# A change to a kernel

A Trainium2 kernel in raw Bass. Each change is traced through the code before it is run; then its result is given, and at the end why.

## The inputs

From the reference program:

~~~python
D_MODEL = 1024
BATCH = 1
SEQ = 1024
DEPTH = 1
PLE_DIM = 256
MLA_HEADS = 8
QK_NOPE = 64
QK_ROPE = 32
V_HEAD = 64
Q_LORA = 384
KV_LORA = 256
ROPE_THETA = 10000.0
Q_BLOCK = 128
SSM_WIDTH = 512
SSM_GROUP = 16
SSM_GROUPS = SSM_WIDTH // SSM_GROUP
SSM_STATE = 64
DT_MIN = 1e-3
DT_MAX = 1e-1
D_FF = 2816
LN_EPS = 1e-5
RMS_EPS = 1e-6
ALPHA = (2.0 * DEPTH) ** 0.25
BETA = (8.0 * DEPTH) ** -0.25
MLA_WIDTH = MLA_HEADS * V_HEAD
SPLIT_POINTS = (Q_LORA,
                Q_LORA + KV_LORA,
                Q_LORA + KV_LORA + QK_ROPE,
                Q_LORA + KV_LORA + QK_ROPE + SSM_WIDTH,
                Q_LORA + KV_LORA + QK_ROPE + SSM_WIDTH + D_MODEL)
IN_COLS = Q_LORA + KV_LORA + QK_ROPE + SSM_WIDTH + 2 * D_MODEL
_first_inputs = first_inputs
_narrow_inputs = first_inputs
CTX_LEN = 256
GRID_W = 64
N_MIXERS = 4
BRANCH_W = D_MODEL // 2
MIX_W = N_MIXERS * BRANCH_W
HEAD_DIM = 64
N_HEADS_A = BRANCH_W // HEAD_DIM
A_CONV = 4
RG_C = 8.0
B_CONV = 3
def setup_inputs(seed=0):
    out = dict(first_inputs(seed))
    for name, value in second_inputs(seed + 1).items():
        if name != "x":
            out[name + "_2"] = value
    return out
def setup_inputs(seed=0):
    import zlib
    import numpy as np
    out = dict(_drawn_inputs(seed))
    spreads = {}
    factors = {'ctx_2': 64.0,
     'c_ctx_2': 64.0,
     'mod_b_2': 8.0,
     'norm_g_2': 8.0,
     'a_wr_2': 64.0,
     'a_br_2': 64.0,
     'a_wi_2': 52.696,
     'a_bi_2': 64.0,
     'a_lam_2': 40.088,
     'b_conv_2': 3.737,
     'c_conv_2': 25.252,
     'c_ln_g_2': 200.0,
     'c_ln_b_2': 200.0,
     'c_pw_2': 7.765,
     'c_pw_b_2': 200.0,
     'd_w_2': 4.682,
     'd_b_2': 200.0,
     'd_scale_2': 31.169,
     'a_conv_2': 8.0}
    for name, (base, spread) in spreads.items():
        noise = np.random.default_rng([zlib.crc32(name.encode()), seed]).standard_normal(out[name].shape)
        drawn = base * np.exp(spread * noise) if base else spread * noise
        out[name] = __import__('jax').numpy.asarray(drawn.astype(out[name].dtype))
    for name, factor in factors.items():
        out[name] = (out[name] * factor).astype(out[name].dtype)
    return out
~~~

## The kernel

This version passes the check below. Parts that the changes do not touch are left out, as marked.

~~~python
import itertools
import numpy as np
import concourse.bass as bass
from concourse import mybir
from concourse.alu_op_type import AluOpType as ALU
F32 = mybir.dt.float32
F32R = mybir.dt.float32r
I32 = mybir.dt.int32
ACT = mybir.ActivationFunctionType
AX = mybir.AxisListType
ALPHA = 2.0 ** 0.25
LN_EPS = 1e-5
# ... lines 13 to 15 left out
NSPLIT, NHS, NTMP = 5, 5, 5
KB = 1024
LNS = ("ln1", "ln2", "ln3", "ln4")
# ... lines 19 to 23 left out
SUMMED = ("ln1", 1), ("ln2", 0), ("ln2", 1), ("ln3", 1), ("ln4", 0)
STATES = (((1, 0), (1, 1)), ((0, 0), (1, 2), (0, 1)), ((1, 3), (0, 2), (1, 4)), ((0, 3), (1, 5), (0, 4)),
          ((1, 6), (0, 5), (1, 7)), ((0, 6), (0, 7)))
# ... lines 27 to 33 stand in the diff
        out.append(("m6", n))
        if n == 2:
            out.append(("down", 0))
        out += [("m5", n), ("m7", n)]
# ... lines 38 to 47 stand in the diff
def hid_slot(f):
    return f % 2 if f < 20 else f - 17
class Signal:
    def __init__(self, sem, step):
        self.sem, self.step, self.n, self.at, self.strict = sem, step, 0, {}, False
    def inc(self, *event):
        self.n += self.step
        self.at[event] = self.n
        return self.sem, self.step
    def same(self, *event):
        self.at[event] = self.n
# ... lines 59 to 63 left out
    def wait_ge(self, *events):
        for sem, value in events:
            if value > self.seen.get(sem.name, 0):
                self.seen[sem.name] = value
                self.do.wait_ge(sem, value)
class Silent:
    def wait_ge(self, *a, **k):
        return self
# ... lines 72 to 74 left out
class Ring:
    def __init__(self, n):
        self.n, self.at, self.ends, self.slot, self.before = n, 0, {}, {}, {}
    def resize(self, n):
        at = self.at % self.n
        self.at, self.n = at if at < n else 0, n
    def restart(self):
        self.at, self.ends = 0, {}
    def take(self, use, *ends):
        i = self.at % self.n
        self.at += 1
        self.slot[use], self.before[use] = i, self.ends.get(i, ())
        self.ends[i] = ends
        return i
    def skip(self):
        self.at += 1
    def free(self, use):
        return [sig(*event) for sig, *event in self.before.get(use, ())]
class Form:
    def __init__(self, kind, loads, piece):
        self.kind, self.loads, self.piece = kind, loads, piece
        self.places, self.before, self.raws = (), [], []
    def column(self):
        return 512 * (self.places[0] % 2) if self.kind != "split" else 0
    def slot(self):
        return self.places[0] // 2
def lay_out(entries):
    forms, order, at, lying, base = [], [0, 1, 2, 3, 4], 0, {}, None
    ring, turn = (), 0
# ... lines 104 to 110 stand in the diff
            ring, turn = [2 * k + i for k in base[:3] for i in range(2)], 0
        if zone == "ring":
# ... lines 113 to 115 left out
        elif zone == "first":
            k = base[len([x for x in entries[:u] if x[1] == "first" and x[2][0] >= loads[0] - 3 and x[2][0] < loads[0]])]
            f.places = (2 * k, 2 * k + 1)
        elif zone == "ahead":
            f.places = (2 * base[4] + piece,)
        elif zone == "turning":
            f.places = (ring[turn % 6],)
            turn += 1
# ... lines 124 to 136 left out
        f.before = sorted({lying[p] for p in f.places if p in lying})
        for p in f.places:
            lying[p] = u
    ends = {}
    for u, f in enumerate(forms):
        for n in f.loads if f.kind not in ("s2", "s4") else ():
            ends[n] = u
    slots, held, earlier = {}, {}, {}
    for u, f in enumerate(forms):
        for n in f.loads:
            if n in slots:
                continue
            some = range(4) if entries[u][1] in ("turning", "ahead") else range(3)
            k = min(some, key=lambda k: (ends[held[k]] if k in held else -1, k))
            slots[n] = k
            if k in held:
                earlier[n] = held[k]
                assert ends[held[k]] < u
# ... lines 155 to 161 stand in the diff
        self.forms, self.taken, self.halved, self.left = forms, 0, 0, set()
        self.limit = len(forms)
    def take(self):
        self.taken += 1
        return self.taken - 1
    def next_half(self):
        while self.halved < self.limit:
            f = self.forms[self.halved]
# ... lines 170 to 176 stand in the diff
    return slice(512 * h, 512 * h + 512)
def group3(out, pairs, first=True, last=True):
# ... lines 179 to 182 left out
def build(nc, t, plan):
    base = -(-nc.sbuf_base // 64) * 64
    forms, raw_slots, raw_earlier, raw_ends = lay_out(plan)
# ... lines 186 to 190 left out
    mm = signal("matmul_done", 1)
    ac = signal("activation_done", 1)
    ve = signal("vector_done", 1)
    po = signal("pool_done", 1)
    w_hi = signal("weight_hi_done", 1)
    w_lo = signal("weight_lo_done", 1)
    def dma(name):
        return signal("dma_" + name, 16)
    def at(name, kb, shape, dt):
        return nc.alloc_sbuf_tensor_at(name, shape, dt, offset=base + int(kb * KB))
    def scratch(name, shape):
        return nc.dram_tensor(name, shape, F32).ap()
    PS = nc.alloc_psum_tensor("PS", [128, 8, 512], F32)
# ... lines 204 to 209 left out
    ident = at("ident", 52, [128, 128], F32)
    ones = at("ones", 52.5, [128, 128], F32)
# ... lines 212 to 214 left out
    X = at("X", 56, [128, 8, 1024], F32)
    XS = at("XS", 88, [128, 2, 8, 1024], F32R)
# ... lines 217 to 223 stand in the diff
    scri = at("scri", 179, [128, 32], I32)
    LAM = at("LAM", 179.125, [128, 3, 32], F32)
# ... lines 226 to 235 left out
    S = at("S", 56, [128, 32, 2, 128], F32)
# ... lines 237 to 280 left out
    CV = at("CV", 152, [128, 4, 1024], F32)
# ... lines 282 to 285 left out
    CNT = at("CNT", 206, [128, 4, 80], F32)
    RW = at("RW", 168, [128, 6, 1024], F32)
# ... lines 288 to 294 stand in the diff
    AB = COLB[:, 152:184]
    MC = COLB[:, 184:312].rearrange("p (g a b) -> p g a b", a=2, b=2)
# ... lines 297 to 303 left out
    sum_at, sum_free, sum_old = {}, {}, {}
    s2_before, s4_before = [], []
# ... lines 306 to 318 stand in the diff
        T1[name] = (u, at(f"T1h_{name}", a, [128, 4, 512], F32R), at(f"T1l_{name}", b, [128, 4, 512], F32R),
                    at(f"T1f_{name}", b, [128, 4, 512], F32))
    def col(name, j=0, n=1):
        o = t["coloff"][name] + j
        return COL[:, o:o + n]
    def blk(u, c, w=128):
        k, o = forms[u].slot(), forms[u].column() + c
        return WS[:, k, 0, o:o + w], WS[:, k, 1, o:o + w]
    def tile_in(n, c=0, w=1024):
        return RAW[:, raw_slots[n], c:c + w] if raw_slots[n] < 3 else RAWX[:, c:c + w]
    def raw(u, c=0, w=1024):
        return tile_in(forms[u].loads[0], c, w)
# ... lines 331 to 343 left out
    def loaded(u):
        return [landed(n) for n in forms[u].loads]
# ... lines 346 to 356 left out
    def bank(*use):
        return PS[:, banks.slot.get(use, 0), :]
# ... lines 359 to 411 left out
    def tensor(e):
# ... lines 413 to 418 left out
        def mms(items):
            for out, l, r, first, last in items:
                done = d.matmul(out, l, r, start=first, stop=last)
            return done
        def trs(items):
            for out, x, idn in items:
                done = d.transpose(out, x, idn)
            return done
        def release(u):
            w.left.add(u)
            mm.same("unit", u)
        def product8(u, h, use, tag, pair=xs_pair, beside=False, within=False):
            if h == 1 and not beside:
                flush()
            e.wait_ge(w_hi(u), w_lo(u), *banks.free(use))
# ... lines 434 to 441 left out
        def product(u, c, n, x_hi, x_lo, h, use, *ready):
            e.wait_ge(w_hi(u), w_lo(u), *banks.free(use), *ready)
            mms(group3(bank(*use), [(blk(u, c + 128 * k), (x_hi[:, k, half(h)], x_lo[:, k, half(h)]))
                                    for k in range(n)])).then_inc(*mm.inc(*use))
        def square_sum(name, h, n, src, width=512):
            use = ("sq", name, h)
            banks.take(use, (ac, "rs", name, h))
            e.wait_ge(ve("ones"), *banks.free(use))
            for k in range(n):
                e.wait_ge(ac("sq", name, h, k))
                mms([(bank(*use)[:, 0:width], ones[:], src(k), k == 0, k == n - 1)]).then_inc(*mm.inc("sq", name, h, k))
        def norm(name, h):
            mean, var = (name, "mean", h), (name, "var", h)
            banks.take(mean, (ve, name, "mean", h))
            e.wait_ge(ve("ones"), ve(name, "sum", 7, h), *banks.free(mean))
            mms([(bank(*mean), ones[:], HELD[:, h, :], True, True)]).then_inc(*mm.inc(*mean))
            banks.take(var, (ac, "rs", name, h))
            yield
            if (name, h) in SUMMED:
                yield
                e.wait_ge(ve(name, "sqs", 7, h), *banks.free(var))
                mms([(bank(*var), ones[:], squares(name, 0, h), True, True)]).then_inc(*mm.inc(name, "var", 7, h))
            else:
                e.wait_ge(*banks.free(var))
                for k in range(8):
# ... lines 467 to 469 left out
                    mms([(bank(*var), ones[:], squares(name, k, h), k == 0, k == 7)]).then_inc(*mm.inc(name, "var", k, h))
# ... lines 471 to 473 left out
        def merge_norm(h):
            mean, var = ("ln2", "mean", h), ("ln2", "var", h)
            banks.take(mean, (ve, "ln2", "mean", h))
            e.wait_ge(ve("ones"), ve("ln2", "sum", 7, h), *banks.free(mean))
            mms([(bank(*mean), ones[:], HELD[:, h, :], True, True)]).then_inc(*mm.inc(*mean))
# ... lines 479 to 481 left out
            mms([(bank(*var), ones[:], squares("ln2", 0, h), True, True)]).then_inc(*mm.inc("ln2", "var", 7, h))
            yield
# ... lines 484 to 503 stand in the diff
            t1, turned_rows = T1[name][0], {"m6": "T2", "m5": "T1", "m7": "T3", "m4": "T4"}
# ... lines 505 to 519 left out
            def m_step(what, n):
                u, use = w.take(), (name, what, n)
                banks.take(use, m_done(*use))
                e.wait_ge(w_hi(u), w_lo(u), *banks.free(use))
                if n == 2 and what in turned_rows:
                    e.wait_ge(ac(name, turned_rows[what], 3), ve(name, turned_rows[what], 3))
                mms(group3(bank(*use), [(blk(u, 128 * k), (rows[what](0, k), rows[what](1, k))) for k in range(4)])).then_inc(
# ... lines 527 to 530 left out
            def down_one(g, m, h, parts):
# ... lines 532 to 534 left out
                for u, _ in parts:
                    e.wait_ge(w_hi(u), w_lo(u))
                for f in fs:
                    e.wait_ge(ac(name, "hs", f, h), ve(name, "hs", f, h))
                mms(group3(bank(*use), [(blk(u, c), (HS[:, hid_slot(f), 0, half(h)], HS[:, hid_slot(f), 1, half(h)]))
# ... lines 540 to 548 left out
            for what, n in steps:
                if what == "down":
                    if n == 0:
# ... lines 552 to 558 stand in the diff
            def last_parts(m):
# ... lines 560 to 567 stand in the diff
                hook()
                if m % 2:
# ... lines 570 to 572 left out
        def latents():
            us = {i: w.take() for i in (1, 2, 0, 3, 4, 5)}
            for n, (i, h) in enumerate(LATENTS):
# ... lines 576 to 579 left out
                e.wait_ge(w_hi(us[i]), w_lo(us[i]), *banks.free(use))
                for k in range(8):
                    if k == 4 and n in (1, 2, 3):
                        hook()
                    e.wait_ge(ac("xs", "ln1", k, h), ve("xs", "ln1", k, h))
# ... lines 585 to 592 left out
        def u_rows():
            us = [w.take() for _ in range(4)]
            for p in range(2):
# ... lines 596 to 598 left out
                for j, u in enumerate(us):
                    e.wait_ge(w_hi(u), w_lo(u))
                    for k in (2 * j, 2 * j + 1):
                        for h in range(2):
                            e.wait_ge(ac("xs", "ln1", k, h), ve("xs", "ln1", k, h))
                    for s in rows:
# ... lines 605 to 610 left out
                        mms(group3(bank("ub", s), pairs, first=j == 0, last=j == 3)).then_inc(*mm.inc("ub", j, s))
# ... lines 612 to 643 left out
        def bt_turn(c):
            for i in range(2):
# ... lines 646 to 648 left out
                trs([(bank(*use)[:, 128 * j:128 * j + 128], BT[:, 4 * c + 2 * i + j // 2, j % 2].rearrange("p s c -> p (s c)"),
                      ident[:]) for j in range(4)]).then_inc(*mm.inc(*use))
# ... lines 651 to 719 left out
        def gate_products():
            parts = state_inputs()
            for i in range(16):
# ... lines 723 to 726 left out
                for h in range(2):
                    use = (("ga", "gb")[i % 2], i // 2, h)
                    banks.take(use, (ac, *use))
                    e.wait_ge(w_hi(u), w_lo(u), *banks.free(use))
# ... lines 731 to 746 left out
        def context_rows():
            for ct in range(4):
                u, use = w.take(), ("vk", ct)
                banks.take(use, (ac, *use))
                e.wait_ge(*loaded(u), ac("cxh", 7), *banks.free(use))
                mms(group(bank(*use)[:, 0:256], [(raw(u, 128 * k, 128), CX[:, k, :]) for k in range(8)])).then_inc(*mm.inc(*use))
                release(u)
        def context_gates():
            for ct in range(4):
                for n in range(2):
                    for q in range(2):
# ... lines 758 to 760 left out
                        mms([(bank(*use)[:, 0:256], GWC[:, ct, 2 * n + q, :], KX[n][:, ct], True, True)]).then_inc(*mm.inc(*use))
# ... lines 762 to 769 left out
        def attention():
# ... lines 771 to 823 left out
            def turn(n):
# ... lines 825 to 901 left out
        def embed():
# ... lines 903 to 905 left out
            for n, (m, h) in enumerate(EMBED):
# ... lines 907 to 917 left out
                e.wait_ge(w_hi(up_), w_lo(up_), ve("pes", 1, h), *banks.free(use2))
                mms(group3(bank(*use2), [(blk(up_, 256 * (m % 4) + 128 * k), pes(k, h)) for k in range(2)])).then_inc(
# ... lines 920 to 931 left out
        def gates(n, ct):
            for s in range(2):
                for q in range(2):
# ... lines 935 to 937 left out
                    mms([(bank(*use), GW[:, 2 * n + q, :], XC[n][:, half(s)], True, True)]).then_inc(*mm.inc(*use))
        def first_planes():
# ... lines 940 to 942 left out
            for h in range(2):
                if h:
                    banks.skip()
                for i, (u, (name, sig, end)) in enumerate(zip(us, names)):
                    use = (name, 0, h)
                    banks.take(use, (sig, end, 0, h))
                    e.wait_ge(w_hi(u), w_lo(u), *banks.free(use))
# ... lines 950 to 959 left out
        def mixer():
            for ct in range(4):
# ... lines 962 to 974 left out
                for h in range(2):
# ... lines 976 to 978 left out
                    mms([(bank(*use), GW[:, 4, :], DV[:, half(h)], True, True)]).then_inc(*mm.inc(*use))
# ... lines 980 to 982 left out
        def c_norm():
            def mean(h):
                use = ("cm", h)
                banks.take(use, (ve, *use))
                e.wait_ge(ve("ones"), ve("cvs", 3, h), *banks.free(use))
                mms([(bank(*use), ones[:], HELD[:, h, :], True, True)]).then_inc(*mm.inc(*use))
            def squared(h):
# ... lines 990 to 992 left out
                mms([(bank(*use), ones[:], tmp("sq", "c", h, 0), True, True)]).then_inc(*mm.inc("sq", "c", h, 3))
# ... lines 994 to 999 left out
        def outputs():
# ... lines 1001 to 1043 left out
            for m in range(4, 8):
# ... lines 1045 to 1048 left out
                e.wait_ge(w_hi(u), w_lo(u), *banks.free(use))
                mms(group3(bank(*use), [(blk(u, c + 128 * k), (AC[:, 0, k, half(1)], AC[:, 1, k, half(1)]))
                                        for k in range(4)], last=False))
                mms(group3(bank(*use), [(blk(us[m // 2], c + 128 * k), xs_pair(k, 1)) for k in range(4)], first=False)).then_inc(
# ... lines 1053 to 1059 left out
            for p in (1, 2):
                for m in range(4):
                    use, u = ("co", m, 1, p), us[m // 2]
                    banks.take(use, (ve, *use))
                    e.wait_ge(w_hi(u), w_lo(u), *banks.free(use))
                    mms(group3(bank(*use)[:, 0:256], [(blk(u, 512 * (m % 2) + 128 * k), (XS[:, 0, k, out_part(p)], XS[:, 1, k, out_part(p)]))
# ... lines 1066 to 1069 left out
        def row_squares(p):
# ... lines 1071 to 1074 left out
            done = mms([(out, ones[:], held_part(p), True, p == 0)])
            if p:
                e.wait_ge(ac("sq", "out", p, 3))
# ... lines 1078 to 1085 stand in the diff
        square_sum("cx", 0, 8, lambda k: tmp("sq", "cx", k // 2)[:, 256 * (k % 2):256 * (k % 2) + 256], width=256)
        glu()
# ... lines 1088 to 1096 left out
        ffn("ln3", "ln2", False)
# ... lines 1098 to 1100 left out
    def scalar(e):
        d, w, side = e.do, Units(forms), iter(())
        def act(out, x, f, bias=0.0, scale=1.0):
            return d.activation(out, x, f, bias=bias, scale=scale)
# ... lines 1105 to 1114 left out
        def halves():
            while (u := w.next_half()) is not None:
                k, o = forms[u].slot(), forms[u].column()
                e.wait_ge(*loaded(u), *summed(u), *[mm("unit", p) for p in forms[u].before])
                act(WS[:, k, 0, o:o + width(u)], source(u), ACT.Copy).then_inc(*w_hi.inc(u))
        def release(*us):
            w.left.update(us)
            halves()
# ... lines 1123 to 1136 left out
        def norm(name, h, dead, to_xs=True):
# ... lines 1138 to 1147 left out
            for k in range(8 if to_xs else 0):
# ... lines 1149 to 1151 left out
                act(XS[:, 0, k, half(h)], X[:, k, half(h)], ACT.Identity, bias=col(name + "_b", k)).then_inc(
# ... lines 1153 to 1156 left out
        def ffn(name, with_mod):
# ... lines 1158 to 1182 left out
            def turned(what, hi, lo):
                for k in range(4):
                    e.wait_ge(ve(name, what + "f", k), *old_rows(name))
# ... lines 1186 to 1200 stand in the diff
                    hook()
                silu(fi, 0)
# ... lines 1203 to 1208 left out
            turned("T2", lambda k: T2[:, 0, k], lambda k: T2f[:, 1, k])
            high(0, 1)
            release(*us[0])
            turned("T4", lambda k: T4[:, 0, k], lambda k: T4f[:, 1, k])
            silu(1, 1)
            high(1, 1)
            release(*us[1])
# ... lines 1216 to 1223 stand in the diff
                        w.take()
                        turned("T1", lambda k: t1h[:, k], lambda k: t1f[:, k])
                        turned("T3", lambda k: XS[:, 0, k, half(1)], lambda k: XSf[:, 1, k, half(1)])
                    for _ in range(4):
                        release(w.take())
                    continue
# ... lines 1230 to 1235 left out
                elif what == "m6":
# ... lines 1237 to 1265 left out
        def latents():
            us = {i: w.take() for i in (1, 2, 0, 3, 4, 5)}
            def copy(n):
                i, h = LATENTS[n]
                e.wait_ge(mm("lat", i, h), mm("ln1", "dn", LAST, 7, 1))
# ... lines 1271 to 1273 left out
            def biased(h):
                for k in range(8):
                    x = X[:, k, half(h)]
                    e.wait_ge(ve("xs", "ln1", k, h), ac("xs", "ln1", k, h))
                    act(x, x, ACT.Identity, bias=col("ln1_b", k)).then_inc(*ac.inc("x1", k, h))
# ... lines 1279 to 1667 left out
        def gates(n, ct):
# ... lines 1669 to 1684 left out
            act(XC[n][:], RG[:], ACT.Identity, bias=ones[:, 0:1], scale=-1.0).then_inc(*ac.inc("gv2", ct, n))
# ... lines 1686 to 1695 left out
        def mixer():
            for ct in range(4):
# ... lines 1698 to 1701 left out
                def first_taps():
                    for n in range(2):
                        e.wait_ge(ac("va", ct, 1), *([ve("y2", ct - 1)] if ct else spilled() + [ve("pad", "va")]))
                        act(XC[n][:], VA[:, 3 * n:3 * n + 1024], ACT.Copy, scale=col("a_conv", 16 * n + ct)).then_inc(
# ... lines 1706 to 1786 left out
        def c_norm():
# ... lines 1788 to 1793 left out
            def scaled(h):
                for k in range(4):
                    x = CV[:, k, half(h)]
                    e.wait_ge(ve("cy", h, k))
                    act(x, x, ACT.Silu, bias=col("c_ln_b", k)).then_inc(*ac.inc("cs", h, k))
# ... lines 1799 to 1811 left out
        def outputs():
# ... lines 1813 to 1839 left out
            def square(m, p, *added, cols=None):
# ... lines 1841 to 1849 left out
                act(X[:, m, c], X[:, m, c], ACT.Copy, scale=col("final_g", m)).then_inc(*ac.inc("fg", m, p))
# ... lines 1851 to 1874 left out
        halves()
# ... lines 1876 to 1882 stand in the diff
        gate_products()
# ... lines 1884 to 1888 left out
        ffn("ln3", False)
# ... lines 1890 to 1892 left out
    def vector(e):
        d, w, side = e.do, Units(forms), iter(())
        x_at = {}
        def tt(out, a, b, op):
            return d.tensor_tensor(out, a, b, op)
# ... lines 1898 to 1901 left out
        def stt(out, a, s, b, op0, op1):
            return d.scalar_tensor_tensor(out=out, in0=a, scalar=s, in1=b, op0=op0, op1=op1)
# ... lines 1904 to 1915 left out
        def sums(u1, u3):
            a11, a12 = (tile_in(u1, 512 * i, 512) for i in range(2))
            a21, a22 = (tile_in(u3, 512 * i, 512) for i in range(2))
            e.wait_ge(landed(u1), landed(u3), *[w_lo(u) for u in sum_free[u1]], *sum_old[u1])
# ... lines 1920 to 1925 left out
        def halves():
            while (u := w.next_half()) is not None:
# ... lines 1928 to 1931 left out
                e.wait_ge(w_hi(u))
                tt(WS[:, k, 1, o:o + width(u)], source(u), WS[:, k, 0, o:o + width(u)].bitcast(F32), ALU.subtract).then_inc(
                    *w_lo.inc(u))
        def release(*us):
            w.left.update(us)
            halves()
        def low(out, x, x_hi):
            return tt(out, x, x_hi.bitcast(F32), ALU.subtract)
# ... lines 1940 to 1950 left out
        def norm(name, h, src, ready, to_xs=True):
# ... lines 1952 to 1968 left out
            def part(k):
# ... lines 1970 to 1972 left out
            for k in range(8):
                x = X[:, k, half(h)]
                e.wait_ge(ve("rs", name, h), ac(name, "sq", 7, h))
                scaled = stt(x, x, col(name + "_g", k), s, ALU.mult, ALU.mult)
                if to_xs:
                    scaled.then_inc(*ve.inc(name, "y", k, h))
                    if k % 4:
                        part(k - 1)
                    if k % 4 == 3:
                        part(k)
                else:
                    scaled.then_inc(*ve.inc(name, "y0", k, h))
# ... lines 1985 to 1997 stand in the diff
            def x_now(k, h):
                return ve(name, "dn", LAST, k, h)
            def times(fi, h):
                use1, use2 = (name, "s1", fi, h), (name, "s2", fi, h)
                e.wait_ge(ac(name, "silu", fi, h), mm(name, "up3", fi, h), *tmps.free(use2))
                stt(tmp(*use2), tmp(*use1), 0.5, bank(name, "up3", fi, h), ALU.mult, ALU.mult).then_inc(*ve.inc(name, "mul", fi, h))
            def low_rows(fi, h, use2):
                e.wait_ge(ac(name, "hs", fi, h), ve(name, "mul", fi, h))
                low(HS[:, hid_slot(fi), 1, half(h)], tmp(*use2), HS[:, hid_slot(fi), 0, half(h)]).then_inc(*ve.inc(name, "hs", fi, h))
# ... lines 2007 to 2034 left out
            def mul(n, h):
                x = tmp(name, "t2" if h else "t1", n)
                e.wait_ge(ac(name, "silu", n, h), ve(name, "c22" if h else "c21", n))
                stt(x, x, 0.5, tmp(name, "t4" if h else "t3", n), ALU.mult, ALU.mult).then_inc(*ve.inc(name, "mul", n, h))
# ... lines 2039 to 2043 left out
            def rows_24():
# ... lines 2045 to 2049 left out
                for k in range(4):
# ... lines 2051 to 2054 left out
                    else:
                        stt(out, x, col(tag + "_b", k + 4), out, ALU.add, ALU.subtract).then_inc(*ve.inc(name, "T2f", k))
                for k in range(4):
# ... lines 2058 to 2061 left out
                    else:
                        stt(out, x, col(tag + "_b", k + 4), T2f[:, 1, k], ALU.add, ALU.subtract).then_inc(*ve.inc(name, "T4f", k))
            def rows_13():
                e.wait_ge(mm(name, "up3", 1, 1), *[mm("unit", p) for p in forms[t1].before])
# ... lines 2066 to 2068 left out
                for k in range(4):
# ... lines 2070 to 2072 left out
                    else:
                        e.wait_ge(ve("db"))
                        stt(out, a, DB[:, k:k + 1], b, ALU.add, ALU.subtract).then_inc(*ve.inc(name, "T3f", k))
# ... lines 2076 to 2086 stand in the diff
                if (m, h) in x_at:
                    e.wait_ge(ve(*x_at[m, h]))
                if g == 0:
                    stt(x, x, ALPHA, bank(*use), ALU.mult, ALU.add).then_inc(*ve.inc(*use))
                elif g == 1 and tag != "x":
                    j = 8 * LNS.index(tag) + m
                    stt(x, bank(*use), AB[:, j:j + 1], x, ALU.add, ALU.add).then_inc(*ve.inc(*use))
# ... lines 2094 to 2107 left out
            for k in range(4):
                turned("T2", k, T2[:, 0, k], T2[:, 1, k], T2f[:, 1, k])
            low_rows(0, 1, (name, "s2", 0, 1))
            release(*us[0])
            for k in range(4):
                turned("T4", k, T4[:, 0, k], T4[:, 1, k], T4f[:, 1, k])
# ... lines 2114 to 2117 left out
            for what, n in product_steps(with_mod):
                for f in late_22:
                    c22(f)
# ... lines 2121 to 2126 stand in the diff
                        w.take()
                        rows_13()
                    for i in range(4):
                        u = w.take()
                        for m in (2 * i, 2 * i + 1):
                            for h in range(2):
                                if n == 0 and i < 2:
                                    if i == 0:
                                        k = 2 * m + h
                                        turned("T1", k, T1[name][1][:, k], t1l[:, k], t1f[:, k])
                                    else:
                                        k = 2 * m + h - 4
                                        turned("T3", k, XS[:, 0, k, half(1)], XS[:, 1, k, half(1)], XSf[:, 1, k, half(1)])
# ... lines 2140 to 2154 left out
                elif what == "m4":
                    c21(n)
                    mul(n, 0)
                elif what == "m3":
# ... lines 2159 to 2164 left out
            for f in late:
                m_low(f, 1)
# ... lines 2167 to 2174 stand in the diff
                down_one(LAST, m, 1)
                norm_add(name, m, 1, X, x_now, held(1))
# ... lines 2177 to 2184 left out
        def latents():
# ... lines 2186 to 2189 left out
            def normal(name, i0, n, h):
                scale = tmp("rs", name, h)
                rstd(name, h, scale)
                for k in range(n):
                    x = LAT[:, i0 + k, half(h)]
                    e.wait_ge(ve("rs", name, h))
                    stt(x, x, col(name + "_norm_g", k), scale, ALU.mult, ALU.mult).then_inc(*ve.inc("lat", name, k, h))
# ... lines 2197 to 2215 left out
        def powers_of(name, out, src, dg, powers, part, shape, negative=False):
# ... lines 2217 to 2220 left out
            tt(out, s_[0], p_[part], ALU.mult).then_inc(*ve.inc(name, part, 0))
            tt(tb, s_[1], p_[1 - part], ALU.mult).then_inc(*ve.inc(name, part, 1))
            e.wait_ge(ve(name, part, 1))
            if negative and part:
                stt(out, out, -1.0, tb, ALU.mult, ALU.subtract).then_inc(*ve.inc(name, part, 2))
            else:
                tt(out, out, tb, ALU.add if part else ALU.subtract).then_inc(*ve.inc(name, part, 2))
            e.wait_ge(ve(name, part, 2))
# ... lines 2229 to 2247 left out
        def direct_tap(c):
            tb = TB[0:16, 0:128].rearrange("p (g k) -> p g k", g=8)
            e.wait_ge(dma("d")("d"))
            tt(tb, ident[0:16, 0:16].unsqueeze(1).to_broadcast([16, 8, 16]),
               DM[0:16, 8 * c:8 * c + 8].unsqueeze(2).to_broadcast([16, 8, 16]), ALU.mult).then_inc(*ve.inc("tpd0", c))
# ... lines 2253 to 2256 left out
        def u_rows():
            us = [w.take() for _ in range(4)]
            e.wait_ge(ve("mt", 5), ve("ssm_end"))
            for v in range(2):
                stt(GC[:, v, :], SC_[:, :, v], 1.0, col("norm_g", 0, 8), ALU.add, ALU.mult).then_inc(*ve.inc("gc", v))
# ... lines 2262 to 2280 left out
        def ssm_steps():
# ... lines 2282 to 2340 left out
            e.wait_ge(ve("ln1", "y", 7, 1), ve("xs", "ln1", 7, 1))
# ... lines 2342 to 2727 left out
        def h_rows(h):
            def part(k):
# ... lines 2730 to 2871 left out
        def mixer():
            for ct in range(4):
# ... lines 2874 to 2898 left out
                cv, taps = CV[:, ct, :], iter(range(31))
# ... lines 2900 to 2948 left out
                for h in range(2):
                    e.wait_ge(mm("dw", ct, h), *tmps.free(("dh", ct, h)))
                    ts(tmp("dh", ct, h), bank("dw", ct, h), col("d_b", ct), col("d_scale", ct), ALU.add, ALU.mult).then_inc(
# ... lines 2952 to 2955 left out
                if ct:
                    for h in range(2):
                        s = HELD[:, h, :]
                        e.wait_ge(ve("cv", ct), ve("cvs", ct - 1, h) if ct > 1 else ve("ln4", "y0", 7, h))
                        tt(s, s if ct > 1 else CV[:, 0, half(h)], CV[:, ct, half(h)], ALU.add).then_inc(*ve.inc("cvs", ct, h))
# ... lines 2961 to 2964 left out
            for h in range(2):
                for k in range(8):
                    e.wait_ge(ac("xs", "ab", k, h))
                    low(XS[:, 1, k, half(h)], ab_row(k, h), XS[:, 0, k, half(h)]).then_inc(*ve.inc("xs", "ab", k, h))
            release(u)
        def c_norm():
            def mean(h):
                e.wait_ge(mm("cm", h))
                ts(HELD[:, h, :], bank("cm", h), 1.0 / 512, None, ALU.mult).then_inc(*ve.inc("cm", h))
            def center(h):
                for k in range(4):
                    x = CV[:, k, half(h)]
                    e.wait_ge(ve("cm", h))
                    tt(x, x, HELD[:, h, :], ALU.subtract).then_inc(*ve.inc("cc", h, k))
# ... lines 2979 to 2983 left out
            def scale(h):
                e.wait_ge(ve("cc", h, 3))
                rstd("c", h, HELD[:, h, :])
                for k in range(4):
                    x = CV[:, k, half(h)]
                    e.wait_ge(ve("rs", "c", h), ac("sq", "c", h, 3))
                    stt(x, x, col("c_ln_g", k), HELD[:, h, :], ALU.mult, ALU.mult).then_inc(*ve.inc("cy", h, k))
            def split(h):
                for k in range(4):
                    e.wait_ge(ac("csh", h, k))
                    low(CVL[:, k, half(h)], CV[:, k, half(h)], CVH[:, k, half(h)]).then_inc(*ve.inc("csl", h, k))
# ... lines 2995 to 3009 left out
        def outputs():
            nonlocal side
            x_in = {}
            def gated_add(use):
# ... lines 3014 to 3016 left out
                stt(x, bank(*use), GATE[:, m, 0:1], x, ALU.mult, ALU.add).then_inc(*ve.inc(*use))
# ... lines 3018 to 3027 left out
            for j in range(2):
                u = w.take()
                for m in (2 * j, 2 * j + 1):
                    for h in range(2):
                        e.wait_ge(mm("cp", m, h), ac("zc", 3, 1), *tmps.free(("cp", m, h)))
                        stt(tmp("cp", m, h), bank("cp", m, h), col("c_pw_b", m), ZC[:, m, half(h)], ALU.add, ALU.mult).then_inc(
# ... lines 3034 to 3036 left out
            for k in range(4):
                e.wait_ge(ac("ac", k))
                low(AC[:, 1, k, :], ACf[:, 1, k, :], AC[:, 0, k, :]).then_inc(*ve.inc("ac", k))
# ... lines 3040 to 3046 left out
            for k in range(4):
                e.wait_ge(ac("cr", k))
                low(XS[:, 1, k, :], XSf[:, 1, k, :], XS[:, 0, k, :]).then_inc(*ve.inc("cr", k))
# ... lines 3050 to 3058 left out
            def add_first(p, m):
                e.wait_ge(ve("cy", min(p, 1), 3), ac("sq", "out", p, m), ac("sq", "out", p, m + 1))
                tt(HELD[:, p, :], tmp("sq", "out", p, m), tmp("sq", "out", p, m + 1), ALU.add).then_inc(*ve.inc("sqs", 1, p))
            def scale_out(p, g):
# ... lines 3063 to 3065 left out
                tt(x, x, r.unsqueeze(1).to_broadcast([128, b - a, r.shape[-1]]), ALU.mult).then_inc(*ve.inc("fin", p, g))
# ... lines 3067 to 3092 left out
            for p in (1, 2):
                for m in range(4):
                    x = X[:, m, out_part(p)]
                    e.wait_ge(mm("co", m, 1, p), ve("do", m, 1))
                    stt(x, bank("co", m, 1, p)[:, 0:256], GATE[:, m, 0:1], x, ALU.mult, ALU.add).then_inc(*ve.inc("co", m, 1, p))
# ... lines 3098 to 3106 left out
        d.memset(ones[:], 1.0).then_inc(*ve.inc("ones"))
        d.memset(EPS[LN_EPS], LN_EPS).then_inc(*ve.inc("eps0"))
        d.memset(EPS[RMS_EPS], RMS_EPS).then_inc(*ve.inc("eps"))
        for h in range(2):
            for k in range(8):
# ... lines 3112 to 3114 left out
                e.wait_ge(ac("xs", "x", k, h), dma(f"x{h}{k // 2}")("x"))
# ... lines 3116 to 3127 stand in the diff
        state_outputs(gate_us)
        glu()
# ... lines 3130 to 3133 left out
        ffn("ln3", "ln2", False, lambda h: ve("ln2", "y", 7, h))
# ... lines 3135 to 3144 left out
    def sync(e):
        d = e.do
        at_unit = 0
        def loads(to):
            nonlocal at_unit
# ... lines 3150 to 3156 stand in the diff
            at_unit = to
        def x_load(h, q):
# ... lines 3159 to 3202 left out
        d.dma_start(ident[:], t["ident"]).then_inc(*dma("const").inc("ident"))
        d.dma_start(COL[:], t["cols"]).then_inc(*dma("const").inc("cols"))
        loads(98)
        e.wait_ge(mm("ln1", "dn", LAST, 7, 1))
# ... lines 3207 to 3327 left out
        e.wait_ge(ve("cv", 3), ve("xc", 1, 3), ve("zam", 3, 1), *spilled())
# ... lines 3329 to 3353 left out
    for count in range(2):
        for program in engines:
            program(Queue(Silent()))
        for s in signals.values():
# ... lines 3358 to 3364 stand in the diff
        @block.sync
# ... lines 3366 to 3388 left out
def ffn_units(w1, w3, w2, mod):
    u1, u3, b2 = by_m(w1), by_m(w3), blocks(w2)
    loads, forms = [], []
    def load(a):
        loads.append(a)
        return len(loads) - 1
    def down(fs):
        b = [b2[f, m] for m in range(8) for f in fs]
        return [np.concatenate(b[8 * j:8 * j + 8], axis=1) for j in range(len(fs))]
# ... lines 3398 to 3403 left out
    for what, n in product_steps(bool(mod)):
        if what in ("m2", "m6") and n not in n3:
            n3[n] = load(u3[n])
        if what == "m1":
            n1[n] = load(u1[n])
            forms.append(("cols", "turning", (n1[n],), 0))
        elif what == "m2":
            forms.append(("cols", "turning", (n1[n],), 1))
        elif what == "m4":
            forms.append(("cols", "turning", (n3[n],), 1))
        elif what == "m7":
            forms.append(("s3", "turning", (n1[n], n3[n]), 0))
        elif what == "m5":
            forms.append(("s1", "turning", (n1[n], n3[n]), 0))
        elif what in ("m6", "m3"):
            forms.append(("s2" if what == "m6" else "s4", "turning", (n1[n], n3[n]), 0))
# ... lines 3420 to 3428 stand in the diff
def cols_of(v):
    return v.reshape(-1, 128).T
def pack(i):
# ... lines 3432 to 3459 left out
    w.append((np.concatenate([uk[k, m] for m in range(4) for k in range(2)], axis=1), "split"))
    w.append((np.concatenate([uv[0], uv[1]], axis=1), "split"))
# ... lines 3462 to 3506 left out
    off, at = {}, 0
# ... lines 3508 to 3510 left out
    cols = np.zeros((128, 384), np.float32)
# ... lines 3512 to 3526 left out
    for a, kind in w:
# ... lines 3528 to 3562 left out
~~~

## The check

Each version is built for the chip and then run in the instruction-level simulator with its race detector on. The run must end, and the outputs must be finite and agree with the reference within bounds. A version can fail by a data race, a semaphore race, a deadlock, NaN or inf, wrong values, a read of memory that it has not written, or a refusal by the build. The simulator fills memory that was never written with NaN and refuses most reads of bytes that still belong to an earlier tile.

## Change 1, to the kernel above

~~~diff
--- before.py
+++ after.py
@@ -27,7 +27,7 @@
 FINISH = ((0, 2), (2, 4), (4, 6), (6, 8)), ((4, 6), (6, 8), (0, 2), (2, 4)), ((4, 6), (6, 8), (0, 2), (2, 4))
 LAST = 9
 def product_steps(with_mod):
-    out, mods = [], 0
+    out, mods, turned = [], 0, 0
     for n in range(2, 22):
         if 2 < n < 21:
             out.append(("m2", n))
@@ -38,10 +38,14 @@
         if 2 < n < 19 and n % 2 == 0:
             out.append(("down", n // 2 - 1))
         if with_mod:
-            for _ in range(2 if n in (3, 5, 7, 9) else 1):
+            for _ in range(2 if n in (3, 6, 9, 12) else 1):
                 out.append(("mod", mods))
                 mods += 1
+            turn = ("turn", mods // 4 - 1) if mods // 4 > turned else None
+            turned = mods // 4
         out += [("m1", n + 1) if n < 21 else ("m2", n), ("m4", n), ("m3", n)]
+        if with_mod and turn:
+            out.append(turn)
     return out
 def columns_of(g):
     return range(2 * g, 2 * g + 2) if g < LAST else range(18, 22)
@@ -104,7 +108,7 @@
     for u, (kind, zone, loads, piece) in enumerate(entries):
         f = Form(kind, loads, piece)
         forms.append(f)
-        if kind == "raw":
+        if kind in ("raw", "vec"):
             continue
         if zone == "first" and base is None:
             base = [order[(at + i) % 5] for i in range(5)]
@@ -155,7 +159,7 @@
             held[k] = n
     assert list(slots) == sorted(slots)
     for u, f in enumerate(forms):
-        f.raws = [ends[earlier[n]] for n in f.loads if n in earlier and forms[ends[earlier[n]]].kind == "raw"]
+        f.raws = [ends[earlier[n]] for n in f.loads if n in earlier and forms[ends[earlier[n]]].kind in ("raw", "vec")]
     return forms, slots, earlier, ends
 class Units:
     def __init__(self, forms):
@@ -170,7 +174,7 @@
             if not all(u in self.left for u in f.before + f.raws):
                 return None
             self.halved += 1
-            if f.kind not in ("raw", "hold"):
+            if f.kind not in ("raw", "vec", "hold"):
                 return self.halved - 1
         return None
 def half(h):
@@ -217,7 +221,6 @@
     XSf = at("XSf", 88, [128, 2, 8, 1024], F32)
     TMP = at("TMP", 192, [128, NTMP, 512], F32)
     HELD = at("HELD", 202, [128, 2, 512], F32)
-    CVS = at("CVS", 206, [128, 8, 4], F32R)
     HS = at("HS", 152, [128, NHS, 2, 1024], F32R)
     LAT = at("LAT", 152, [128, 6, 1024], F32)
     scr = at("scr", 176, [128, 24, 32], F32)
@@ -288,7 +291,6 @@
     ZC = at("ZC", 60, [128, 4, 1024], F32)
     AC = at("AC", 152, [128, 2, 4, 1024], F32R)
     ACf = at("ACf", 152, [128, 2, 4, 1024], F32)
-    CHI, CLO = CVS[:, :, 0:2], CVS[:, :, 2:4]
     cvec, STAT, GL = COLB[:, 0:16].rearrange("p (k v) -> p k v", v=2), COLB[:, 32:64], COLB[:, 64:96]
     GC = COLB[:, 96:136].rearrange("p (a k) -> p a k", k=8)
     HST = COLB[:, 136:152].rearrange("p (c n) -> p c n", n=2)
@@ -306,13 +308,13 @@
     for u, f in enumerate(forms):
         if f.kind == "s2":
             pieces = {forms[v].piece: v for v in range(u - 12, u + 12) if forms[v].kind == "cols" and forms[v].loads == (f.loads[0],)}
-            sum_at[min(u, pieces[1])] = f.loads
+            sum_at[u] = f.loads
             sum_free[f.loads[0]] = [pieces[0], *s2_before, *s4_before]
             sum_old[f.loads[0]] = [mm("wo", 2, 1)] if u > len(forms) // 2 else []
             s2_before = [u]
         elif f.kind == "s4":
             s4_before = [u]
-    banks, tmps, misc = Ring(7), Ring(NTMP), Ring(2)
+    banks, tmps, misc = Ring(8), Ring(NTMP), Ring(2)
     T1 = {}
     for name, u in zip(("ln1", "ln3"), [u for u, f in enumerate(forms) if f.kind == "hold"]):
         a, b = 4 * forms[u].places[0], 4 * forms[u].places[2]
@@ -484,20 +486,12 @@
         def mod_turn(m):
             use = ("mt", m)
             banks.take(use, (ve, "mt", m))
-            e.wait_ge(ac("mod", m), dma("const")("cols"), *banks.free(use))
-            trs([(bank(*use)[:, 4 * j:4 * j + 4], HELD[0:4, m % 2, 128 * j:128 * j + 128], ident[0:4, 0:4])
-                 for j in range(4)]).then_inc(*mm.inc(*use))
-        def mod_unit(n):
-            m, q = divmod(n, 4)
-            if q == 0 and m:
-                mod_turn(m - 1)
-                e.wait_ge(ac("mod", m - 1))
-            us = [w.take(), w.take()]
-            e.wait_ge(w_hi(us[1]), w_lo(us[1]), ac("cvs"), ve("cvs"))
-            mms([(PS[0:4, 7, :], CVS[:, 2 * q + k, :], blk(us[k], 0, 512)[r], q + k + r == 0, q + k + r == 5)
-                 for k in range(2) for r in range(2)]).then_inc(*mm.inc("mod", n))
-            for u in us:
-                release(u)
+            e.wait_ge(ve("mv", 4 * m + 3), ve("ones"), *banks.free(use))
+            for j in range(4):
+                for v in range(2):
+                    done = d.matmul(bank(*use)[:, 2 * j + v:2 * j + v + 1], HELD[:, v, 128 * j:128 * j + 128], ones[:, 0:1],
+                                    start=True, stop=True)
+            done.then_inc(*mm.inc(*use))
         def ffn(name, tag, with_mod):
             nonlocal side
             rows, steps = t_rows(name), product_steps(with_mod)
@@ -552,7 +546,9 @@
                         w.take()
                     down_pair(n)
                 elif what == "mod":
-                    mod_unit(n)
+                    release(w.take())
+                elif what == "turn":
+                    mod_turn(n)
                 else:
                     m_step(what, n)
             us = [w.take() for _ in range(4)]
@@ -560,8 +556,6 @@
                 return [(us[m // 2], 512 * (m % 2) + 128 * q) for q in range(4)]
             for m in range(8):
                 down_one(LAST, m, 0, last_parts(m))
-                if m == 1 and with_mod:
-                    mod_turn(5)
             side = norm(name, 0)
             for m in range(8):
                 down_one(LAST, m, 1, last_parts(m))
@@ -1078,8 +1072,6 @@
                 done = mms([(out, ones[:], tmp("sq", "out", p, 3)[:, 0:256], False, True)])
             done.then_inc(*mm.inc("sq", "out", p, 7))
         ffn("ln1", "x", True)
-        banks.resize(8)
-        banks.ends[7] = ((ac, "mod", 5),)
         latents()
         u_rows()
         gate_products()
@@ -1186,15 +1178,6 @@
                     if what == "T1":
                         e.wait_ge(*[mm("unit", p) for p in forms[t1].before])
                     act(hi(k), lo(k), ACT.Copy).then_inc(*ac.inc(name, what, k))
-            def mod_unit(n):
-                m, q = divmod(n, 4)
-                us = [w.take(), w.take()]
-                if q == 3:
-                    e.wait_ge(mm("mod", n))
-                    if m > 1:
-                        e.wait_ge(mm("mt", m - 2))
-                    act(HELD[0:4, m % 2, :], PS[0:4, 7, :], ACT.Copy).then_inc(*ac.inc("mod", m))
-                release(*us)
             us = {fi: (w.take(), w.take()) for fi in (0, 1)}
             for fi in (0, 1):
                 for _ in range(2):
@@ -1216,8 +1199,10 @@
             tmps.skip()
             late = []
             for what, n in product_steps(with_mod):
+                if what == "turn":
+                    continue
                 if what == "mod":
-                    mod_unit(n)
+                    release(w.take())
                     continue
                 if what == "down":
                     if n == 0:
@@ -1876,7 +1861,6 @@
         e.wait_ge(dma("const")("cols"))
         act(cvec, col("cvec", 0, 16).rearrange("p (k v) -> p k v", v=2), ACT.Silu).then_inc(*ac.inc("cv"))
         e.wait_ge(ac("cv"))
-        act(CHI, cvec, ACT.Copy).then_inc(*ac.inc("cvs"))
         ffn("ln1", True)
         latents()
         u_rows()
@@ -1985,13 +1969,26 @@
                 x_at[k, h] = (name, "y", k, h)
                 if k % 4 == 3:
                     yield
+        def mod_unit(n):
+            m, q = divmod(n, 4)
+            u = w.take()
+            e.wait_ge(*loaded(u), ac("cv"))
+            for k in range(2):
+                for v in range(2):
+                    x, c = HELD[:, v, :], cvec[:, 2 * q + k, v:v + 1]
+                    if q + k == 0:
+                        d.tensor_scalar(x, raw(u, 512 * k, 512), c, None, ALU.mult).then_inc(*ve.inc("ms", n, k, v))
+                    else:
+                        e.wait_ge(ve("ms", n, 0, v) if k else ve("ms", n - 1, 1, v))
+                        stt(x, raw(u, 512 * k, 512), c, x, ALU.mult, ALU.add).then_inc(*ve.inc("ms", n, k, v))
+            ve.same("mv", n)
+            ve.same("vec", u)
+            release(u)
         def mod_turn(m):
             e.wait_ge(mm("mt", m), dma("const")("cols"))
-            part = bank("mt", m)[:, 0:16].rearrange("p (a r v) -> p a r v", a=4, r=2)
             out = MOD[:, 4 * m:4 * m + 4, :]
-            tt(out, part[:, :, 0], col("mod_b", 4 * m, 4).unsqueeze(2).to_broadcast([128, 4, 2]), ALU.add).then_inc(*ve.inc("mt0", m))
-            e.wait_ge(ve("mt0", m))
-            tt(out, out, part[:, :, 1], ALU.add).then_inc(*ve.inc("mt", m))
+            tt(out, bank("mt", m)[:, 0:8].rearrange("p (a v) -> p a v", v=2),
+               col("mod_b", 4 * m, 4).unsqueeze(2).to_broadcast([128, 4, 2]), ALU.add).then_inc(*ve.inc("mt", m))
         def ffn(name, tag, with_mod, held):
             nonlocal side
             t1, _, t1l, t1f = T1[name]
@@ -2076,11 +2073,6 @@
             def turned(what, k, hi, lo, f):
                 e.wait_ge(ac(name, what, k), *([ve(name, "T4f", k)] if what == "T2" else ()))
                 low(lo, f, hi).then_inc(*ve.inc(name, what, k))
-            def mod_unit(n):
-                m, q = divmod(n, 4)
-                if q == 0 and m:
-                    mod_turn(m - 1)
-                release(w.take(), w.take())
             def down_one(g, m, h):
                 x, use = X[:, m, half(h)], (name, "dn", g, m, h)
                 e.wait_ge(mm(*use))
@@ -2121,6 +2113,9 @@
                 late_22 = []
                 if what == "mod":
                     mod_unit(n)
+                    continue
+                if what == "turn":
+                    mod_turn(n)
                     continue
                 if what == "down":
                     if n == 0:
@@ -2167,8 +2162,6 @@
             us = [w.take() for _ in range(4)]
             for m in range(8):
                 down_one(LAST, m, 0)
-                if m == 1 and with_mod:
-                    mod_turn(5)
                 norm_add(name, m, 0, X, x_now, held(0))
             side = norm(name, 0, X, x_now)
             for m in range(8):
@@ -3116,12 +3109,10 @@
                 low(XS[:, 1, k, half(h)], X[:, k, half(h)], XS[:, 0, k, half(h)]).then_inc(*ve.inc("xs", "x", k, h))
         w.limit = len(forms)
         halves()
-        e.wait_ge(ac("cvs"))
-        low(CLO, cvec, CHI).then_inc(*ve.inc("cvs"))
         e.wait_ge(dma("const")("cols"))
         ts(AB, col("ln1_b", 0, 32), ALPHA, None, ALU.mult).then_inc(*ve.inc("ab"))
         tt(DB, col("ln2_b", 4, 4), col("ln2_b", 0, 4), ALU.subtract).then_inc(*ve.inc("db"))
-        ffn("ln1", "x", True, lambda h: mm("mt", 4 + h))
+        ffn("ln1", "x", True, lambda h: mm("mt", 5))
         latents()
         gate_us = u_rows()
         ssm_scan(gate_us)
@@ -3150,7 +3141,7 @@
             for n in range(at_unit, to):
                 if n in raw_earlier:
                     u = raw_ends[raw_earlier[n]]
-                    e.wait_ge(mm("unit", u) if forms[u].kind == "raw" else w_lo(u))
+                    e.wait_ge(mm("unit", u) if forms[u].kind == "raw" else ve("vec", u) if forms[u].kind == "vec" else w_lo(u))
                 if raw_slots[n] == 3 and n > 100:
                     e.wait_ge(mm("wo", 2, 1))
                 d.dma_start(tile_in(n), t["W"][n]).then_inc(*dma(f"unit{raw_slots[n]}").inc(n))
@@ -3358,7 +3349,7 @@
             s.n = 0
         for ring in (banks, tmps, misc):
             ring.restart()
-        banks.n = 7
+        banks.n = 8
     for s in signals.values():
         s.strict = True
     with nc.Block() as block:
@@ -3420,9 +3411,11 @@
         else:
             if what == "down" and n == 0:
                 forms.append(("hold", "hold", (), 0))
-            for a in (down(columns_of(n)) if what == "down" else [mod[n]]):
+            for a in down(columns_of(n)) if what == "down" else ():
                 k = load(a)
                 forms += [("cols", "turning", (k,), 0), ("cols", "turning", (k,), 1)]
+            if what == "mod":
+                forms.append(("vec", "turning", (load(mod[n]),), 0))
     for j, a in enumerate(down(columns_of(LAST))):
         forms.append(("split", "last", (load(a),), j))
     return [(loads, forms)]
~~~

### Trace

1. Hunks in order.
- `product_steps`: the doubled mods move to n = 3, 6, 9, 12; `("turn", m)` steps appear after m3.
- `lay_out`, `f.raws`, `next_half`: new kind "vec", with no place in WS and no hi/lo split.
- CVS, CHI, CLO go (SBUF at 206 KiB).
- `sum_at` is keyed by the s2 form; `banks` is 8 from the start.
- PE: `mod_unit` goes; `mod_turn` does eight one-column matmuls from HELD into the "mt" bank. `mod_turn(5)` and the `resize(8)` go.
- Scalar: `mod_unit` and the CHI copy go; mod only releases.
- Vector: new `mod_unit` accumulates in HELD; `mod_turn` is one add; `held` becomes `mm("mt", 5)`; CLO goes.
- Sync: a slot last used by a vec waits `ve("vec", u)`.
- `banks.n = 8` on restart; `ffn_units` emits one vec form per mod.

2. Steps by hand. Mods after each n: 2→1, 3→3, 4→4 (turn 0), 5→5, 6→7, 7→8 (turn 1), 8→9, 9→11, 10→12 (turn 2), 11→13, 12→15, 13→16 (turn 3), 17→20 (turn 4), 21→24 (turn 5). There are 24 mods and 6 turns. No pair crosses a multiple of 4, so at each turn exactly 4m+4 mods have run. `ve("mv", 4*m + 3)` therefore names the latest one.

3. Form counts. Each engine takes one unit per mod: PE `release(w.take())`, scalar the same, vector `u = w.take()`. No engine takes one for a turn, and `ffn_units` falls to its else branch for a turn and appends nothing. The loop `for a in down(...) if what == "down" else ()` parses as a conditional iterable. Loads still number one per mod, so `loads(98)` keeps its count. The ring loses 48 turning forms, and 48 mod 6 = 0, so its phase at the end is unchanged.

4. Does anything read `places` of a vec form? `slot()` and `column()` are called from `blk` and `halves`. `next_half` never returns a vec, and no `blk` takes one now. `before` lists come from `lying`, where a vec is never entered. This closes.

5. Raw slots. At a mod of step n, the n1 tile has ended at m7 (at n = 21 it lives on until m2) and n3 lives until m4, so at most one or two of four slots are live. The smallest end is below u, and `assert ends[held[k]] < u` holds, also for the doubled mods.

6. Reload of a slot after a vec. Sync waits `ve("vec", u)`, set by `ve.same` after the fourth increment of that unit. The four DVE reads have completed by that value, provided the counter rises in order; the Trainium skill, in its page on PSUM, states that VectorE's queue is strict FIFO. The vector waited `*loaded(u)` first, so no two loads of one slot share its semaphore in flight.

7. Can the vector engine hang on a load that waits for its own later vec? `next_half` stops at a form until `f.raws` are in `left`, and vec is now included. Sync loads in order, but a form with an earlier load comes no later and stops the walk first. The exception would be `sums`, which waits `landed(u1), landed(u3)`. Keyed on the m2 form (piece 1, loads only n1), it would wait for n3 unguarded. Keyed on u, the s2 form has `loads = (n1, n3)`, so `raws` covers both. The new `sum_at[u]` closes exactly this hole.

8. Does the later sum break an order? s2 (m6) precedes m5, m7, m3 of the same n in `product_steps`, so sums still come before every form needing them. `sum_free` holds pieces[0] and the previous s2 and s4, all earlier than u. At n = 21 piece 1 comes after m6, and min was already u. Could the scalar wait in `summed(u)` while the vector waits for a later scalar act? Six turning forms before m6(n), for n < 21, is m5(n-1) where no down intervenes; the scalar and vector handling of m5 is left out, so this stays a small open risk.

9. `sum_old` uses `u > len(forms) // 2`, and the total falls by 24. An ln1 s2 form would be caught only if ln1 held more than half the forms. By a rough count ln1 has about 208 and ln3 about 184; the units between and after (six latents, four u_rows, gates, embed, mixer, outputs) exceed the difference of 24. It closes on that count, though the full list is left out.

10. HELD. First writer: `tensor_scalar` at q + k = 0 overwrites, so nothing unwritten is read. Each later `stt` waits `ve("ms", n, 0, v)` or `ve("ms", n - 1, 1, v)`, the last write of the same v; that wait matters because the Trainium skill's VectorE page says DRAIN does not make a same-engine read-after-write safe. Reuse for m+1: the vector has run `mod_turn(m)`, which waits `mm("mt", m)`, signalled after all eight matmuls. First `norm_add` waits `held(h)` = `mm("mt", 5)`. Both halves are covered, since each turn reads both v. The scalar's old HELD writes are gone.

11. Operands. `c` is `cvec[:, 2*q + k, v:v+1]`, [128, 1] F32, index at most 7; `ac("cv")` is waited. `raw(u, 512*k, 512)` matches the old `blk(us[k], 0, 512)` columns. All SBUF inputs start at partition 0. Signature `tensor_scalar(x, raw, c, None, ALU.mult)` matches the form of the `ts` calls.

12. `mod_turn` arithmetic. lhsT `HELD[:, v, 128j:128j+128]`, K = M = 128; rhs `ones[:, 0:1]`; out [128, 1] at column 2j+v. This sums over partitions the products over all eight chunks, in fp32, as the norms already do with ones. The vector reads columns 0:8 as (a v), matching 2j+v, with one PSUM input. Do eight `start=True` writes in a bank harm each other? The Trainium skill's PSUM page says first_mm clears bits and not data, and nothing accumulates later. `done.then_inc` hangs on the last matmul; matmuls finish in program order.

13. Banks. Bank 7 no longer has a private accumulator, so the ring may own it; removing `banks.ends[7]` leaves no stale owner. "mt" takes a bank freed by `ve("mt", m)`. At n = 7 the use eight back is m3(6), freed in step 6 on the printed order. The vector meets the turn after m3 like PE, so the mutual waits run forward: mods, PE turn, vector add. Later ring phases differ from before, but each take waits its own predecessor.

14. Leftovers. `ac("mod", ...)`, `ac("cvs")`, `ve("cvs")` as bare events have no printed reader left; `ve("cvs", k, h)` is another event. `u_rows` waits `ve("mt", 5)`, still incremented. The vector's mod branch already ended in `continue`, as the scalar's did, and the new turn branch ends in one too.

15. Weighing. The riskiest new access is sync's reload of a raw slot over the vector's direct reads. `ve("vec", u)` orders it, and `f.raws` with `sum_at[u]` keeps it from hanging. Second is HELD reuse, closed by `mm("mt", m)`. What remains is a possible deadlock from later sums or the shifted ring, with no printed line showing one. The forecast is that the version passes.

Verdict before the run: it passes the check (chance of passing: 77 in 100).

### Result

The version passed the check. It also gave the right result on a Trainium2 chip.

## Why change 1 passed

A near version failed with a data race:

~~~text
RaceCondition: Single-core race (core 0)
WRITE(HELD_67) without proper synchronization with prior op READ(HELD_67) which is PE instruction #1005, but this WRITE is only synchronized with PE instructions through #968.
Prior Instruction I-2441 :  PE Matmult wait:S[vector_done]>=230 out=[dt.float32@PS_set+2048:[[4096, 128], [1, 1]]] in=[dt.float32@ones_59_set:[[128, 128], [1, 1]], dt.float32@HELD_67_set:[[1024, 128], [1, 128]]] start_tensor_calc=True stop_tensor_calc=True tile_size=(128, 128) tile_position=(0, 0) 
[cut]
~~~

From that version to this one:

~~~diff
--- before.py
+++ after.py
@@ -39,5 +39,5 @@
             out.append(("down", n // 2 - 1))
         if with_mod:
-            for _ in range(2 if n in (3, 5, 7, 9) else 1):
+            for _ in range(2 if n in (3, 6, 9, 12) else 1):
                 out.append(("mod", mods))
                 mods += 1
~~~

The easiest break is HELD between two groups of four mod units. In `mod_unit` the first write of a group, `d.tensor_scalar(x, raw(u, 512 * k, 512), c, None, ALU.mult)`, waits only for `*loaded(u), ac("cv")`. Nothing there waits for the PE reads in `mod_turn`. The order comes from placement: the vector queue passes `e.wait_ge(mm("mt", m), dma("const")("cols"))` before unit 4m+4.

That holds only if no doubled step crosses a multiple of four. With `(3, 6, 9, 12)` the totals are 4 after n = 4, 8 after n = 7, 12 after n = 10 and 16 after n = 13.

With `(3, 5, 7, 9)` they run 4, 6, 7, 9: step 7 issues units 7 and 8, and turn 1 follows after m3. Unit 8 then overwrites HELD with no wait on that turn. The message fits: the earlier read is a PE matmul of 128 HELD columns against one column of ones, and the HELD write lacks that synchronization. The write is not named; unit 8 is likely.

The kernel before the change used the same tuple safely: its sums lay in PSUM bank 7, its `mod_unit` called `mod_turn(m - 1)` at `q == 0`, and its HELD rows alternated by `m % 2`. The rule comes from the code.

The trace in hindsight. The forecast was right. Step 2 decided it, by counting that no pair crosses a multiple of 4, together with step 10, which tied HELD reuse to `mm("mt", m)`. Recounted, the 24 mods, the six turns, the 48 lost ring forms and the fall of 24 in the total agree with the code. Step 15 ranked the raw slot reload above HELD reuse; the near version broke at HELD.

Steps 8, 9, 13 and 14 rested partly on left-out lines or rough counts. The pass settles, in the simulator, the open doubt about a deadlock from later sums or the shifted ring.

To carry over. When an accumulator moves to a buffer whose reuse is ordered only by where the draining step stands in a schedule, count the schedule and check that no burst starts the next group before that drain.
